# A change to a kernel

A Trainium2 kernel in raw Bass. Each change is traced through the code before it is run; then its result is given, and at the end why.

## The inputs

From the reference program:

~~~python
D_MODEL = 1024
BATCH = 1
SEQ = 512
DEPTH = 1
DEC_BATCH = 1
DEC_SEQ = 64
PAST_LEN = 128
CHUNK = 64
D_CONV = 1024
CONV_A_WIDTH = 3
N_HEADS = 8
HEAD_K = 128
HEAD_V = 128
QK_DIM = N_HEADS * HEAD_K
V_DIM = N_HEADS * HEAD_V
QKV_DIM = 2 * QK_DIM + V_DIM
CONV_QKV_WIDTH = 4
IN_DIM = 3 * D_CONV + QKV_DIM + V_DIM + 2 * N_HEADS + 2 * D_MODEL
N_GROUPS = 4
EXPERTS_PER_GROUP = 8
N_EXPERTS = N_GROUPS * EXPERTS_PER_GROUP
TOP_K = 2
D_EXPERT = 256
EPS = 1e-6
kernel_name = "hybrid_conv_gdn_hmoe_stream_step"
~~~

The reference program's inputs, by name, type and shape:

~~~text
x_prompt: float32 [1, 512, 1024]
x_sample: float32 [1, 64, 1024]
cache_conv_a: float32 [1, 1, 2, 1024]
cache_conv_qkv: float32 [1, 1, 3, 3072]
state_gdn: float32 [1, 1, 8, 128, 128]
norm1_g: float32 [1, 1024]
w_in: float32 [1, 1024, 9232]
conv_a_w: float32 [1, 3, 1024]
w_out_a: float32 [1, 1024, 1024]
conv_qkv_w: float32 [1, 4, 3072]
a_log: float32 [1, 8]
dt_bias: float32 [1, 8]
onorm_g: float32 [1, 128]
w_out_b: float32 [1, 1024, 1024]
w_o: float32 [1, 1024, 1024]
norm2_g: float32 [1, 1024]
w_router_group: float32 [1, 1024, 4]
b_router_group: float32 [1, 4]
w_router_expert: float32 [1, 1024, 32]
b_router_expert: float32 [1, 32]
w_gate: float32 [1, 32, 1024, 256]
w_up: float32 [1, 32, 1024, 256]
w_down: float32 [1, 32, 256, 1024]
final_g: float32 [1024]
~~~

## The kernel

This version passes the check below. Parts that the changes do not touch are left out, as marked.

~~~python
from contextlib import ExitStack
import numpy as np
import concourse.bass as bass
from concourse import mybir
F32 = mybir.dt.float32
F32R = mybir.dt.float32r
I32 = mybir.dt.int32
ALU = mybir.AluOpType
ACT = mybir.ActivationFunctionType
X = mybir.AxisListType.X
P = 128
D = 1024
KC = D // P
# ... lines 14 to 16 left out
UNITS = 5
# ... lines 18 to 55 left out
def encoder_layer(nc, A, O):
# ... lines 57 to 62 left out
    with top:
        def sem(name):
            return top.enter_context(nc.semaphore(name))
# ... lines 66 to 79 left out
        before = const[:, C_BEFORE:C_BEFORE + P]
# ... lines 81 to 88 left out
        small_sb = sb(top, "stats", [P, 64])
        epsq = small_sb[:, 60:62]
# ... lines 91 to 179 left out
        x2 = sb(a2, "x2", [P, UNITS, D])
# ... lines 181 to 197 left out
        g2row = sb(p3, "g2row", [P, D])
# ... lines 199 to 221 left out
        tn = sb(p3, "tn", [P, UNITS, D])
# ... lines 223 to 236 left out
        xb = [sb(p4, f"xb{k}", [P, D]) for k in range(2)]
# ... lines 238 to 259 left out
        x_square, x_root, x_recip, x_scaled = (sem(f"x_{s}") for s in ("square", "root", "recip", "scaled"))
# ... lines 261 to 381 left out
        def gdn_scalar(act, p, g):
# ... lines 383 to 396 left out
            if step == 2 and k == LAST - 1:
                act.wait_ge(s["t_turned"], n)
                w = level_units(k) * P
                act.activation(TT[:, 0:w], wideB[:, 0:w], ACT.Copy).then_inc(s["tt_set"], 1)
            c, step = chunk_at(p)
            if step == 1:
                act.wait_ge(s["tx_done"], 4 * g + c + 1)
                for j, u in enumerate(chunk_units(c)):
                    ins = act.activation(vr[:, U[u]], wideB[:, 512 + j * P:512 + (j + 1) * P], ACT.Copy,
                                         scale=st[:, ST_BRK + u:ST_BRK + u + 1])
# ... lines 407 to 562 left out
        def split_high(act, i, t):
            act.wait_ge(w_in[t % 3], 16 * (3 * i + t // 3 + 1))
            wait(act, proj_done, 2 * TILES * i + 2 * (t - 2))
            act.activation(whi[t % 3][:, :, :], wraw[t % 3][:, :, :], ACT.Copy).then_inc(w_high, 1)
# ... lines 567 to 573 left out
        def proj_scalar(act, p, i, last=False):
# ... lines 575 to 580 left out
            if part == PER - 1 and t < TC:
                act.wait_ge(proj_done, 2 * TILES * i + h + 1)
                src = proj[h % 3]
                if t in (TQ, TK, TV):
                    wait(act, conv_step, 12 * (i - 1) + 4 * (t - TQ) + 4)
                    wait(act, tail_kept, 2 * (i - 1) + 1)
                    for lo, count, first, stream in PIECES[hh]:
                        c = padded(first, stream, 3)
                        ins = act.activation(raw[:, t - TQ, c:c + count], src[:, lo:lo + count], ACT.Copy)
# ... lines 590 to 592 left out
                elif t in (TGA, TGB):
                    wait(act, gate_out, 32 * i)
                    ins = act.activation(gate[t - TGA][:, hh * HALF:(hh + 1) * HALF], src[:, 0:HALF], ACT.Tanh,
                                         scale=0.5)
                else:
                    wait(act, tail_kept, 2 * i)
                    wait(act, a_step, 3 * i)
                    for lo, count, first, stream in PIECES[hh]:
                        c = padded(first, stream, 2)
                        ins = act.activation(ubuf[:, c:c + count], src[:, lo:lo + count], ACT.Copy)
# ... lines 603 to 693 left out
        xT_added, o_back, x2_set, oT_zero = (sem("o_" + k) for k in ("added", "back", "x2", "zero"))
        sq_set, ss_set, wrg_set = (sem(k) for k in ("sq_set", "ss_set", "wrg_set"))
        n_names = "logits out scaled".split()
        nx = {k: sem("n_" + k) for k in n_names}
        p3_in, route, route_act, route_pe, zero_set, zero_out = (sem(k) for k in
                                                                 ("p3_in", "route", "route_act", "route_pe", "zero_set", "zero_out"))
# ... lines 700 to 713 left out
        def root_table(act, column):
            act.activation(small_sb[:, column:column + 1], epsq[:, 1:2], ACT.Sqrt)
# ... lines 716 to 721 left out
        def x_turned_tensor(pe, c):
            pe.wait_ge(x_scaled, c + 1)
# ... lines 724 to 752 left out
        def decays_scalar(act, part):
# ... lines 754 to 759 left out
            act.activation(row[:, 0, :], basb[:, :, 0:HEADS], ACT.Tanh, scale=0.5).then_inc(dec_act, 1)
            act.wait_ge(dec_dve, 3)
            act.activation(row[:, 3, :], row[:, 2, :], ACT.Exp, scale=-1.0).then_inc(dec_act, 1)
# ... lines 763 to 815 left out
        def rows_scalar(act):
            act.wait_ge(s["rows_turned"], 1)
            act.activation(rowt[:, :], small[0:2 * HEADS * UNITS, 128:256], ACT.Copy).then_inc(s["rows_kept"], 1)
# ... lines 819 to 843 left out
        def fill_scalar(act, p):
# ... lines 845 to 847 left out
            if p < YA_PARTS:
                j = 2 * p
                act.activation(xnh[:, j:j + 2, 0:TOK], ya[:, j:j + 2, :], ACT.Copy).then_inc(ya_high, 1)
# ... lines 851 to 853 left out
            if p in YB_AT:
# ... lines 855 to 857 left out
                act.activation(ybh[:, j, :], yb[:, j, :], ACT.Copy).then_inc(yb_high, 1)
# ... lines 859 to 901 left out
        def back_tensor(pe, q, k):
            n = q - 2 * KC
            pe.wait_ge(xT_added, n + 1)
            wait(pe, x2_set, n)
# ... lines 906 to 913 left out
            mm.then_inc(nx["logits"], 1)
# ... lines 915 to 926 left out
        def out_split_high(act, q, k):
# ... lines 928 to 935 left out
            act.activation(whi[w][:, :, :], wraw[w][:, :, :], ACT.Copy).then_inc(p2_high, 1)
# ... lines 937 to 941 left out
        def mix_high(act, q, k):
            m = q - KC
            act.wait_ge(m_sum, m + 1)
            act.activation(mh[:, at(m), :].rearrange("p a m -> p (a m)"), mix[k][:, :], ACT.Copy, scale=0.5)\
               .then_inc(m_high, 1)
        def x2_evict(act, q, k):
# ... lines 948 to 951 left out
            act.activation(x2[:, :, n * P:(n + 1) * P], wideA[:, 0:UW].rearrange("p (u m) -> p u m", m=P),
                           ACT.Copy).then_inc(x2_set, 1)
        def phase2_scalar(act):
            act.wait_ge(s["yb_set"], HEADS)
            act.activation(ybh[:, HEADS - 1, :], yb[:, HEADS - 1, :], ACT.Copy).then_inc(yb_high, 1)
# ... lines 957 to 974 left out
                if q == 3 * KC - 4:
                    weights_high(act, 0, 0, PART_A)
                if q == 3 * KC - 3:
                    weights_high(act, 0, 0, PART_B)
        def mix_a(dve, q):
            dve.wait_ge(g_in[q % 2], 16 * (q // 2 + 1))
            dve.wait_ge(y_done, 2 * q + 2)
            for hh in range(2):
                h = slice(hh * HALF, (hh + 1) * HALF)
                ins = dve.scalar_tensor_tensor(ya[:, q, h], gate[q % 2][:, h], 1.0, proj[(2 * q + hh) % 3][:, 0:HALF],
                                               ALU.add, ALU.mult)
            ins.then_inc(mixed, 1)
        def mix_b(dve, q, k):
            m = q - KC
            if isinstance(q, int):
                dve.wait_ge(g_in[k], 16 * (q // 2 + 1))
            else:
                dve.wait_ge(g_in[k], 8 * (q - k) + 16)
            dve.wait_ge(y_done, 2 * q + 2)
            for hh in range(2):
                h = slice(hh * HALF, (hh + 1) * HALF)
                ins = dve.scalar_tensor_tensor(mix[k][:, h], tg[k][:, h], 1.0, banks[k][hh][:, 0:HALF],
                                               ALU.add, ALU.mult)
            ins.then_inc(mixed, 1)
            dve.wait_ge(mixed, q + 1)
            dve.tensor_tensor(mix[k][:, :], mix[k][:, :], ya[:, at(m), :].rearrange("p a m -> p (a m)"), ALU.add)\
               .then_inc(m_sum, 1)
            dve.wait_ge(m_high, m + 1)
            dve.scalar_tensor_tensor(ml[:, at(m), :].rearrange("p a m -> p (a m)"), mix[k][:, :], 0.5,
                                     mh[:, at(m), :].bitcast(F32).rearrange("p a m -> p (a m)"),
                                     ALU.mult, ALU.subtract).then_inc(m_low, 1)
        def xT_add(dve, q, k):
            n = q - 2 * KC
            dve.wait_ge(g_in[k], 16 * (q // 2 + 1))
            dve.wait_ge(y_done, 2 * q + 2)
            wait(dve, nx["logits"], n - 1)
            for hh in range(2):
                h = slice(hh * HALF, (hh + 1) * HALF)
                ins = dve.tensor_tensor(oT[k][:, h], banks[k][hh][:, 0:HALF], xT[k][:, h], ALU.add)
            ins.then_inc(xT_added, 1)
        def ss_part(dve, q, k):
            n = q - 2 * KC
            dve.wait_ge(sq_set, n + 1)
            dve.tensor_reduce(ss[:, n, :], sqn[k][:, :].rearrange("p (u m) -> p u m", m=P), X, ALU.add)\
               .then_inc(ss_set, 1)
        def phase2_vector(dve):
            yb_low_part(dve, HEADS - 1)
            out_split_low(dve, KC + 1, 1)
            mix_b(dve, KC, 0)
            with dve.Fori(KC // 2 + 1, KC) as j:
                out_split_low(dve, 2 * j, 0)
                mix_b(dve, 2 * j - 1, 1)
                out_split_low(dve, 2 * j + 1, 1)
                mix_b(dve, 2 * j, 0)
            out_split_low(dve, 2 * KC, 0)
            mix_b(dve, 2 * KC - 1, 1)
            out_split_low(dve, 2 * KC + 1, 1)
            dve.wait_ge(p3_in, 48)
            dve.tensor_tensor(wrg[:, :, :], wr[:, :, :], g2col[:, :].unsqueeze(2).to_broadcast([P, KC, LOGITS]), ALU.mult)\
               .then_inc(wrg_set, 1)
            dve.wait_ge(oT_zero, 1)
            for q in range(2 * KC, 3 * KC):
                xT_add(dve, q, q % 2)
                if q + 2 < 3 * KC:
                    out_split_low(dve, q + 2, q % 2)
                if q < 3 * KC - 1:
                    ss_part(dve, q, q % 2)
                if q == 3 * KC - 4:
                    weights_low(dve, 0, 0, PART_A)
                if q == 3 * KC - 3:
                    weights_low(dve, 0, 0, PART_B)
            ss_part(dve, 3 * KC - 1, 1)
        def phase3_scalar(act):
            x2_evict(act, 3 * KC - 1, 1)
            act.wait_ge(nx["logits"], KC)
            act.wait_ge(oT_zero, 1)
            for hh in range(2):
                ins = act.activation(lgT[0:LOGITS, hh * HALF:(hh + 1) * HALF], wideB[0:LOGITS, 512 * hh:512 * hh + HALF],
                                     ACT.Copy)
            ins.then_inc(route_act, 1)
# ... lines 1055 to 1065 stand in the diff
            act.activation(small_sb[:, 55:56], epsq[:, 1:2], ACT.Silu)
            act.wait_ge(x_scaled, 2 * UNITS)
            act.wait_ge(nx["out"], 16)
            weights_high(act, 1, 1, PART_A)
            weights_high(act, 1, 1, PART_B)
        def phase3_tensor(pe):
            pe.wait_ge(route_act, 1)
            for c in range(UNITS):
                mm = pe.transpose(small[:, LOGITS * c:LOGITS * (c + 1)], lgT[0:LOGITS, U[c]], ident[0:LOGITS, 0:LOGITS])
            mm.then_inc(route_pe, 1)
            pe.wait_ge(route, R_PAIRS)
            E = EXPERTS
            pairs = r32[0][:, :, :].rearrange("p u e -> p (u e)")
            pe.matmul(proj[0][:, 0:UNITS * E], before, pairs, start=True, stop=False)
            for j in range(1, UNITS):
                pe.matmul(proj[0][:, E * j:E * UNITS], ones, pairs[:, 0:E * (UNITS - j)], start=False,
                          stop=(j == UNITS - 1))
            mm = pe.matmul(proj[1][:, 0:UNITS * E], ones, pairs, start=True, stop=True)
            mm.then_inc(route_pe, 1)
        def phase3_vector(dve):
            dve.wait_ge(ss_set, KC)
            dve.tensor_reduce(small_sb[:, 0:UNITS], ss[:, :, :].rearrange("p q u -> p u q"), X, ALU.add)\
               .then_inc(ss_set, 1)
            dve.wait_ge(x_root, 2 * UNITS)
            dve.reciprocal(small_sb[:, 16:16 + UNITS], small_sb[:, 8:8 + UNITS]).then_inc(x_recip, UNITS)
            dve.wait_ge(x_recip, 2 * UNITS)
            dve.wait_ge(route_pe, 1)
            chain = [0]
            def link(ins):
                chain[0] += 1
                ins.then_inc(route, 1)
                dve.wait_ge(route, chain[0])
            def over(ap, axis, shape):
                return ap.unsqueeze(axis).to_broadcast(shape)
            def first_largest(values, count, top_row, index_row, tmp, chosen):
                shape = [P, UNITS, count]
                iota = over(misc[:, M_IOTA:M_IOTA + count], 1, shape)
                link(dve.tensor_reduce(r5[:, top_row, :], values, X, ALU.max))
                link(dve.tensor_tensor(tmp, values, over(r5[:, top_row, :], 2, shape), ALU.is_equal))
                link(dve.scalar_tensor_tensor(tmp, tmp, -64.0, iota, ALU.mult, ALU.add))
                link(dve.tensor_reduce(r5[:, index_row, :], tmp, X, ALU.min))
                link(dve.scalar_tensor_tensor(chosen, iota, -64.0, over(r5[:, index_row, :], 2, shape),
                                              ALU.add, ALU.is_equal))
            n = GROUPS + EXPERTS
            link(dve.tensor_tensor(lg[:, :, :], small[:, 0:UNITS * n].rearrange("p (u n) -> p u n", n=n),
                                   over(small_sb[:, 16:16 + UNITS], 2, [P, UNITS, n]), ALU.mult))
            link(dve.tensor_tensor(lg[:, :, :], lg[:, :, :], over(misc[:, M_RBIAS:M_RBIAS + n], 1, [P, UNITS, n]),
                                   ALU.add))
            first_largest(lg[:, :, 0:GROUPS], GROUPS, 0, 1, r4[1][:, :, :], r4[0][:, :, :])
            link(dve.tensor_tensor(r4[0][:, :, :], r4[0][:, :, :],
                                   over(misc[:, M_VALID:M_VALID + UNITS], 2, [P, UNITS, GROUPS]), ALU.mult))
            shape4 = [P, UNITS, GROUPS, PER_GROUP]
            def grouped(t):
                return t.rearrange("p u (g e) -> p u g e", g=GROUPS)
            link(dve.tensor_tensor(grouped(r32[0][:, :, :]), grouped(lg[:, :, GROUPS:n]), over(r4[0][:, :, :], 3, shape4),
                                   ALU.mult))
            link(dve.tensor_reduce(r8[0][:, :, :], r32[0][:, :, :].rearrange("p u (g e) -> p u e g", g=GROUPS), X,
                                   ALU.add))
            first_largest(r8[0][:, :, :], PER_GROUP, 4, 5, r8[4][:, :, :], r8[1][:, :, :])
            link(dve.scalar_tensor_tensor(r8[2][:, :, :], r8[1][:, :, :], -3.0e38, r8[0][:, :, :], ALU.mult, ALU.add))
            first_largest(r8[2][:, :, :], PER_GROUP, 6, 7, r8[4][:, :, :], r8[3][:, :, :])
            for k, chosen in ((0, r8[1]), (1, r8[3])):
                link(dve.tensor_tensor(grouped(pair[:, k, :, :]), over(r4[0][:, :, :], 3, shape4),
                                       over(chosen[:, :, :], 2, shape4), ALU.mult))
            link(dve.tensor_tensor(r32[0][:, :, :], pair[:, 0, :, :], pair[:, 1, :, :], ALU.add))
            assert chain[0] == R_PAIRS, chain
            link(dve.tensor_tensor(r4[2][:, :, :], lg[:, :, 0:GROUPS], over(r5[:, 0, :], 2, [P, UNITS, GROUPS]),
# ... lines 1133 to 1138 stand in the diff
            shape = [P, UNITS, E]
            earlier = proj[0][:, 0:UNITS * E].rearrange("p (u e) -> p u e", e=E)
            total = ex[:, 0, :]
            link(dve.tensor_copy(rank0[:, :], earlier[:, :, 0]))
            for u in range(UNITS):
                ins = dve.tensor_scalar(pick0[:, u, :], misc[:, M_IOTA:M_IOTA + BR], rank0[:, u:u + 1], r32[0][:, u, 0:1],
                                        ALU.is_equal, ALU.mult)
            ins.then_inc(pick_set, 1)
            link(dve.tensor_reduce(total, proj[1][:, 0:UNITS * E].rearrange("p (u e) -> p e u", e=E), X, ALU.add))
            link(dve.tensor_tensor_scan(ex[:, 2, :], ones[:, 0:E], total, 0.0, ALU.mult, ALU.add))
            link(dve.tensor_tensor(ex[:, 2, :], ex[:, 2, :], total, ALU.subtract))
            link(dve.tensor_tensor(r32[1][:, :, :], earlier, over(ex[:, 2, :], 1, shape), ALU.add))
            link(dve.tensor_tensor(pick[:, :, :, :], pair[:, :, :, :], over(r32[1][:, :, :], 1, both), ALU.mult))
# ... lines 1152 to 1157 stand in the diff
            link(dve.tensor_copy(slot_x[:, :], ex[:, 4, :]))
            link(dve.tensor_scalar(ex[:, 1, :], total, float(BR), None, ALU.is_gt))
            for k in range(2, (TOK - 1) // BR + 1):
                link(dve.scalar_tensor_tensor(ex[:, 1, :], total, float(BR * k), ex[:, 1, :], ALU.is_gt, ALU.add))
            link(dve.tensor_tensor_scan(ex[:, 3, :], ones[:, 0:E], ex[:, 1, :], 0.0, ALU.mult, ALU.add))
            link(dve.tensor_copy(table[0:1, TB_COUNT:TB_COUNT + 1], ex[0:1, 3, E - 1:E]))
            link(dve.tensor_tensor(ex[:, 3, :], ex[:, 3, :], ex[:, 1, :], ALU.subtract))
            dve.wait_ge(route_act, 3)
            link(dve.tensor_reduce(r5[:, 2, :], r4[3][:, :, :], X, ALU.add))
            link(dve.scalar_tensor_tensor(r5[:, 3, :], r5[:, 9, :], 1.0, r5[:, 2, :], ALU.add, ALU.mult))
            link(dve.reciprocal(coef[:, 0, :], r5[:, 3, :]))
            link(dve.tensor_tensor(coef[:, 1, :], coef[:, 0, :], r5[:, 9, :], ALU.mult))
            iota_e = misc[:, M_IOTA:M_IOTA + E]
            link(dve.tensor_tensor(ex[:, 4, :], ex[:, 3, :], iota_e, ALU.subtract))
            link(dve.tensor_scalar(ex[:, 4, :], ex[:, 4, :], float(E - 1), float(BR), ALU.add, ALU.mult))
            link(dve.scalar_tensor_tensor(r32[1][:, :, :], earlier, float(BR), over(ex[:, 4, :], 1, shape),
                                          ALU.is_ge, ALU.mult))
            link(dve.tensor_tensor(r32[1][:, :, :], r32[1][:, :, :], earlier, ALU.add))
            link(dve.scalar_tensor_tensor(r32[1][:, :, :], over(iota_e, 1, shape), float(BR), r32[1][:, :, :],
                                          ALU.mult, ALU.add))
            link(dve.tensor_tensor(pick[:, :, :, :], pair[:, :, :, :], over(r32[1][:, :, :], 1, both), ALU.mult))
            link(dve.tensor_reduce(r5[:, 10:12, :], pick[:, :, :, :], X, ALU.add))
            link(dve.tensor_copy(slot_y[:, :].rearrange("p (k u) -> p k u", k=2), r5[:, 10:12, :]))
            one = [1, OVER, E]
            further = misc[0:1, M_IOTA:M_IOTA + OVER]
            link(dve.tensor_tensor(bt[0:1, 0, :, :], over(ex[0:1, 3, :], 1, one), over(further, 2, one), ALU.is_le))
            link(dve.tensor_reduce(brow[0:1, 0, :], bt[0:1, 0, :, :], X, ALU.add))
            link(dve.tensor_scalar(brow[0:1, 0, :], brow[0:1, 0, :], -1.0, None, ALU.add))
            link(dve.tensor_copy(table[0:1, TB_EXPERT:TB_EXPERT + OVER], brow[0:1, 0, :]))
            link(dve.tensor_tensor(bt[0:1, 1, :, :], over(misc[0:1, M_IOTA:M_IOTA + E], 1, one),
                                   over(brow[0:1, 0, :], 2, one), ALU.is_equal))
            link(dve.scalar_tensor_tensor(ex[0:1, 5, :], ex[0:1, 3, :], -float(BR), ex[0:1, 2, :], ALU.mult, ALU.add))
            link(dve.tensor_tensor(bt[0:1, 2, :, :], bt[0:1, 1, :, :], over(ex[0:1, 5, :], 1, one), ALU.mult))
            link(dve.tensor_reduce(brow[0:1, 1, :], bt[0:1, 2, :, :], X, ALU.add))
            link(dve.scalar_tensor_tensor(brow[0:1, 2, :], further, float(BR), brow[0:1, 1, :], ALU.mult, ALU.add))
            link(dve.tensor_scalar(brow[0:1, 2, :], brow[0:1, 2, :], float(BR), float(SLOTS), ALU.add, ALU.min))
            link(dve.tensor_copy(table[0:1, TB_ROW:TB_ROW + OVER], brow[0:1, 2, :]))
            assert chain[0] == ROUTE_STEPS, chain
        HIDDEN_AT, DOWN_AT = 9, 12
        def rows_turned(pe, b, k, arrived=None):
            pe.wait_ge(*(arrived or (e_x[k], 8 * (b - k) + 16 * k)))
            wait(pe, e_xl, b)
            v = xb[k][0:BR, :].rearrange("s (p c) -> s c p", c=KC)
            for c in range(KC):
                mm = pe.transpose(wideA[:, c * P:c * P + BR], v[:, c, :], ident[0:BR, 0:BR])
            mm.then_inc(e_xt, 1)
        def gate_up(pe, b, k, r, hidden=None, between=None):
            pe.wait_ge(e_lows[PART_A], b + 1)
            pe.wait_ge(e_xl, b + 1)
            wait(pe, e_hid, b - 1)
            for j in range(3 * KC):
                c, term = divmod(j, 3)
                if hidden and j == HIDDEN_AT:
                    hidden()
                if j == DOWN_AT:
                    if between:
                        between()
                    pe.wait_ge(e_lows[PART_B], b + 1)
                x = (xbh, xbl, xbh)[term][k][:, c, :]
                w = (ehi[k], ehi[k], elo[r])[term][:, 0:GU].rearrange("p (w c n) -> p w c n", w=2, c=KC)[:, :, c, :]
                mm = pe.matmul(proj[k][0:BR, :].rearrange("p (w n) -> p w n", w=2), x, w, start=(j == 0),
                               stop=(j == 3 * KC - 1))
            mm.then_inc(e_gu, 1)
        def hidden_turned(pe, b, k):
            pe.wait_ge(e_hid, b + 1)
            wait(pe, e_hl, b)
            v = hid[k][0:BR, :].rearrange("s (p c) -> s c p", c=2)
            for c in range(2):
                mm = pe.transpose(proj[2][:, c * BR:(c + 1) * BR], v[:, c, :], ident[0:BR, 0:BR])
            mm.then_inc(e_ht, 1)
        def down(pe, b, k, r):
            pe.wait_ge(e_hl, b + 1)
            pe.wait_ge(e_lows[PART_D], b + 1)
            wait(pe, e_y, b)
            for n in range(2):
                for j in range(6):
                    c, term = divmod(j, 3)
                    x = (hth, htl, hth)[term][k][:, c, :]
                    w = (ehi[k], ehi[k], elo[r])[term][:, GU + c * D + 512 * n:GU + c * D + 512 * (n + 1)]
                    mm = pe.matmul(wideB[0:BR, 512 * n:512 * (n + 1)], x, w, start=(j == 0), stop=(j == 5))
# ... lines 1238 to 1256 left out
        def first_rows(pe):
            pe.wait_ge(pick_set, 1)
            pe.wait_ge(x_scaled, 2 * UNITS)
            for c in range(KC):
                for u in range(UNITS):
                    v = tn[:, u, :].rearrange("s (p c) -> s c p", c=KC)
# ... lines 1263 to 1288 left out
        def weights_high(act, b, r, part, arrived=None):
# ... lines 1290 to 1303 left out
            act.activation(part_of(ehi[k], part), part_of(eraw[r], part), ACT.Copy).then_inc(e_highs[part], 1)
# ... lines 1305 to 1311 left out
        def rows_high(act, b, k):
            act.wait_ge(e_xt, b + 1)
            act.activation(xbh[k][:, :, :], turned_rows, ACT.Copy).then_inc(e_xh, 1)
# ... lines 1315 to 1322 left out
        def hidden_high(act, b, k):
            act.wait_ge(e_ht, b + 1)
            act.activation(hth[k][:, :, :], turned_hidden, ACT.Copy).then_inc(e_hh, 1)
        def y_copy(act, b, k, stored=None):
# ... lines 1327 to 1331 left out
            act.activation(yout[k][0:BR, :], wideB[0:BR, :], ACT.Copy).then_inc(e_y, 1)
# ... lines 1333 to 1387 left out
        def phase4_vector(dve):
# ... lines 1389 to 1405 left out
            dve.tensor_copy(small_sb[0:1, 59:60], epsq[0:1, 1:2]).then_inc(o_kept, 1)
        def phase5_scalar(act):
            root_table(act, 58)
            for c in range(UNITS):
# ... lines 1410 to 1412 left out
                act.activation(fsq[r, :], fx[c][r, :], ACT.Square, accum_out=small_sb[r, c:c + 1]).then_inc(x_square, 1)
                act.wait_ge(x_square, UNITS + c + 1)
                act.activation(small_sb[r, 8 + c:9 + c], small_sb[r, c:c + 1], ACT.Sqrt, scale=1.0 / D,
# ... lines 1416 to 1419 left out
        def y_final(act, c):
            act.wait_ge(x_scaled, 2 * UNITS + c + 1)
            act.dma_start(O["y"][c * P:c * P + frames(c).stop, :], fx[c][frames(c), :]).then_inc(f_out, 16)
        def normed(dve, c):
            r = frames(c)
            dve.wait_ge(x_root, 2 * UNITS + c + 1)
            dve.reciprocal(small_sb[r, 16 + c:17 + c], small_sb[r, 8 + c:9 + c]).then_inc(x_recip, 1)
            dve.wait_ge(x_recip, 2 * UNITS + c + 1)
            dve.scalar_tensor_tensor(fx[c][r, :], fx[c][r, :], small_sb[r, 16 + c:17 + c], fgrow[r, :], ALU.mult,
                                     ALU.mult).then_inc(x_scaled, 1)
        def phase5_vector(dve):
            dve.wait_ge(p3_in, 16 * (UNITS + 4))
# ... lines 1432 to 1466 left out
        def _(sp):
# ... lines 1468 to 1541 left out
            sp.dma_start(wr[:, :, :], A["w_router"]).then_inc(p3_in, 16)
            sp.dma_start(g2col[:, :], A["g2col"]).then_inc(p3_in, 16)
            xT_load(2 * KC + 1, 1)
            sp.dma_start(g2row[:, :], A["g2row"]).then_inc(p3_in, 16)
# ... lines 1546 to 1549 left out
            sp.wait_ge(x2_set, 8)
            sp.dma_start(scr_x2.rearrange("(c p) d -> p c d", p=P), x2[:, :, :]).then_inc(nx["out"], 16)
# ... lines 1552 to 1560 left out
                if not (isinstance(b, int) and b + RING >= EXPERTS):
                    sp.wait_ge(e_gu, b + 1)
                    gate_up_load(b + RING, r, e_w[r])
            for b in range(RING):
                expert_loads(b, b)
            with sp.Fori(1, EXPERTS // RING - 1) as i:
                for r in range(RING):
                    expert_loads(RING * i + r, r)
            expert_loads(EXPERTS - RING, 0)
            y_store(EXPERTS - 4, 0)
            sp.wait_ge(e_dn, EXPERTS - 3)
            for c in range(UNITS):
                rows = frames(c).stop
                sp.dma_start(fx[c][0:rows, :], scr_x2[c * P:c * P + rows, :]).then_inc(p3_in, 16)
            sp.dma_start(fgrow[:, :], A["final_row"]).then_inc(p3_in, 16)
            for b in range(EXPERTS - 3, EXPERTS):
                y_store(b, b % 2)
            def further(j):
                e = sp.value_load(table[0:1, at(j + TB_EXPERT)], min_val=0, max_val=EXPERTS - 1)
                r = sp.value_load(table[0:1, at(j + TB_ROW)], min_val=0, max_val=SLOTS)
                sp.wait_ge(e_y, j + EXPERTS)
                sp.dma_start(xb[0][0:BR, :], scr_rows[at(r, BR), :]).then_inc(e_w[FURTHER], 16)
                gate_up_load(e, FURTHER, e_w[FURTHER])
                down_load(e, FURTHER, e_w[FURTHER])
                sp.wait_ge(e_y, j + (EXPERTS + 1))
                sp.dma_start(scr_y[at((j + EXPERTS) * BR, BR), :], yout[0][0:BR, :]).then_inc(e_out[0], 16)
            further_blocks(sp, further)
            sp.wait_ge(f_out, 16 * UNITS)
            sp.wait_ge(s["s_out"], 32 * HEADS)
            sp.wait_ge(tails_out, 16)
        @block.gpsimd
        def _(pool):
            pool.memset(epsq[:, 0:1], EPS * P)
            pool.memset(epsq[:, 1:2], EPS).then_inc(zeroed, 1)
            pool.wait_ge(zeroed, 1)
            pool.memset(xin[4][STREAM:P, :], 0.0).then_inc(zeroed, 1)
            pool.wait_ge(zeroed, 2)
            pool.memset(zero[:, :], 0.0).then_inc(zero_set, 1)
            pool.wait_ge(zero_set, 1)
            pool.wait_ge(x_scaled, UNITS)
            pool.memset(raw[:, :, 0:3], 0.0)
            pool.memset(ubuf[:, 0:2], 0.0)
            pool.memset(sq[0:16, TOK:UW], 0.0)
            pool.memset(sil[:, :, TOK:UW], 0.0).then_inc(zeroed, 1)
            pool.wait_ge(par_in, 16 * 3)
            proj_pool(pool, 0)
            tails_pool(pool, 0, 0)
            tails_pool(pool, 0, 1)
            pool.wait_ge(dec_dve, DEC_STEPS)
            pool.wait_ge(dec_act, DEC_ACTS)
            pool.wait_ge(s["rows_out"], 16)
            row_load(pool, 0)
            proj_pool(pool, 1)
            gdn_pool(pool, 0)
            tails_pool(pool, 1, 0)
            tails_pool(pool, 1, 1)
            with pool.Fori(2, HEADS) as i:
                proj_pool(pool, i)
                gdn_pool(pool, i - 1)
                tails_pool(pool, i, 0)
                tails_pool(pool, i, 1)
            gdn_pool(pool, HEADS - 1, last=True)
            pool.wait_ge(tail_kept, 2 * HEADS)
            pool.dma_start(O["tails"], tails[:, :, :]).then_inc(tails_out, 16)
            pool.wait_ge(s["s_out"], 32 * HEADS)
            pool.wait_ge(tails_out, 16)
            def first_experts(b, gate=None):
                for piece, load in enumerate((gate_in, up_in, down_in)):
                    if gate:
                        pool.wait_ge(gate[0], gate[1] + gate[2] * piece)
                    load(pool, b, b, first_in[b])
            pool.wait_ge(s["yb_set"], HEADS)
            first_experts(1, (mixed, KC + 2, 1))
            first_experts(2, (mixed, KC + 5, 1))
            pool.wait_ge(y_done, 4 * KC)
            pool.wait_ge(m_low, KC)
            pool.memset(lgT[0:LOGITS, TOK:UW], 0.0)
            pool.memset(oT[0][:, TOK:UW], 0.0)
            pool.memset(oT[1][:, TOK:UW], 0.0).then_inc(oT_zero, 1)
            first_experts(0, (y_done, 4 * KC + 2, 2))
# ... lines 1641 to 1656 stand in the diff
                        bass.IndirectOffsetOnAxis(slot_row[0:rows, k * UNITS + c:k * UNITS + c + 1], axis=0),
                        tn[0:rows, c, :], None).then_inc(spread_rows, 16)
            pool.wait_ge(spread_rows, 16 * 2 * UNITS)
            def rows_in(b):
                k = b % 2
                wait(pool, e_xt, b - 1)
                pool.indirect_dma_start(
                    xb[k][0:BR, :], None, scr_rows[0:SLOTS, :],
                    bass.IndirectOffsetOnAxis(slot_x[0:BR, b:b + 1], axis=0),
                    bounds_check=SLOTS - 1, oob_is_err=False).then_inc(e_x[k], 16)
            pool.wait_ge(route, R_PLACES + 3)
            pool.wait_ge(oT_zero, 3)
            for b in range(1, 3):
                rows_in(b)
            for b in range(EXPERTS):
                if b + 3 < EXPERTS:
                    rows_in(b + 3)
            pool.wait_ge(route, ROUTE_STEPS)
            pool.wait_ge(e_out[0], 8 * EXPERTS)
            pool.wait_ge(e_out[1], 8 * EXPERTS)
            pool.wait_ge(o_kept, 1)
            pool.wait_ge(zero_out, 16 * (OVER + 1))
            for c in range(UNITS):
                rows = frames(c).stop
                for k in range(2):
                    pool.indirect_dma_start(
                        fy[k][c][0:rows, :], None, scr_y[:, :],
                        bass.IndirectOffsetOnAxis(slot_y[0:rows, k * UNITS + c:k * UNITS + c + 1], axis=0))\
                        .then_inc(pool_in[c], 16)
        @block.scalar
        def _(act):
            act.wait_ge(zeroed, 1)
            root_table(act, 56)
            for c in range(UNITS + 2):
                if c < UNITS:
                    act.wait_ge(x_in[c], 16)
                    if c == 4:
                        act.wait_ge(zeroed, 2)
                    wait(act, x_square, c)
                    act.activation(sqx[:, :], xin[c][:, :], ACT.Square, accum_out=small_sb[:, c:c + 1])\
                       .then_inc(x_square, 1)
                    act.wait_ge(x_square, c + 1)
                    act.activation(small_sb[:, 8 + c:9 + c], small_sb[:, c:c + 1], ACT.Sqrt, scale=1.0 / D,
                                   bias=epsq[:, 1:2]).then_inc(x_root, 1)
                if c > 1:
                    act.wait_ge(x_turned, c - 1)
                    act.activation(xnh[:, :, (c - 2) * P:(c - 1) * P], wide(c)[:, :].rearrange("p (k m) -> p k m", k=KC),
                                   ACT.Copy).then_inc(x_high, 1)
                if c == 3:
                    split_high(act, 0, 0)
            split_high(act, 0, 1)
            act.wait_ge(par_in, 16 * 3)
            act.activation(w16h[:, :, :], w16[:, :, :], ACT.Copy).then_inc(ba_w, 1)
            act.wait_ge(zeroed, 3)
            act.wait_ge(ba_w, 2)
            for p in range(POS):
                proj_scalar(act, p, 0)
                if DECAY_AT.get(p) is not None:
                    decays_scalar(act, DECAY_AT[p])
                if p == ROWS_AT:
                    rows_scalar(act)
            act.wait_ge(zero_out, 16)
            for p in range(POS):
                both_scalar(act, p, 1, 0)
            with act.Fori(2, HEADS - 1) as i:
                for p in range(POS):
                    both_scalar(act, p, i, i - 1)
            for p in range(POS):
                both_scalar(act, p, HEADS - 1, HEADS - 2, last=True)
            for p in range(POS):
                if p == 0:
                    fill_scalar(act, p)
                gdn_scalar(act, p, HEADS - 1)
                if p > 0:
                    fill_scalar(act, p)
            phase2_scalar(act)
            phase3_scalar(act)
            phase4_scalar(act)
            phase5_scalar(act)
        @block.vector
        def _(dve):
            for c in range(UNITS + 2):
                if c < UNITS:
                    dve.wait_ge(x_root, c + 1)
                    dve.reciprocal(small_sb[:, 16 + c:17 + c], small_sb[:, 8 + c:9 + c]).then_inc(x_recip, 1)
                    dve.wait_ge(x_recip, c + 1)
                    if c == 0:
                        dve.wait_ge(g1_in, 16)
                    dve.scalar_tensor_tensor(xin[c][:, :], xin[c][:, :], small_sb[:, 16 + c:17 + c], g1row[:, :],
                                             ALU.mult, ALU.mult).then_inc(x_scaled, 1)
# ... lines 1747 to 1825 left out
def kernel(x_prompt, x_sample, cache_conv_a, cache_conv_qkv, state_gdn, norm1_g, w_in, conv_a_w, w_out_a,
# ... lines 1827 to 1849 left out
    arrays = {
# ... lines 1851 to 1860 left out
        "g2row": spread(norm2_g[0]),
# ... lines 1862 to 1884 left out
~~~

## The check

Each version is built for the chip and then run in the instruction-level simulator with its race detector on. The run must end, and the outputs must be finite and agree with the reference within bounds. A version can fail by a data race, a semaphore race, a deadlock, NaN or inf, wrong values, a read of memory that it has not written, or a refusal by the build. The simulator fills memory that was never written with NaN and refuses most reads of bytes that still belong to an earlier tile.

## Change 1, to the kernel above

~~~diff
--- before.py
+++ after.py
@@ -1055,11 +1055,6 @@
             act.wait_ge(ss_set, KC + 1)
             act.activation(small_sb[:, 8:8 + UNITS], small_sb[:, 0:UNITS], ACT.Sqrt, scale=1.0 / D, bias=epsq[:, 1:2])\
                .then_inc(x_root, UNITS)
-            act.wait_ge(x_recip, 2 * UNITS)
-            act.wait_ge(x2_set, KC)
-            for c in range(UNITS):
-                act.activation(tn[:, c, :], x2[:, c, :], ACT.Copy, scale=small_sb[:, 16 + c:17 + c])\
-                   .then_inc(nx["scaled"], 1)
             act.wait_ge(route, R_GAP)
             act.activation(r4[3][:, :, :], r4[2][:, :, :], ACT.Exp).then_inc(route_act, 1)
             act.activation(r5[:, 9, :], r5[:, 8, :], ACT.Exp).then_inc(route_act, 1)
@@ -1133,6 +1128,12 @@
                                    ALU.subtract))
             link(dve.tensor_tensor(r5[:, 8, :], r5[:, 6, :], r5[:, 4, :], ALU.subtract))
             assert chain[0] == R_GAP, chain
+            def normed_unit(c):
+                dve.scalar_tensor_tensor(tn[:, c, :], x2[:, c, :], small_sb[:, 16 + c:17 + c], g2row[:, :],
+                                         ALU.mult, ALU.mult).then_inc(x_scaled, 1)
+            dve.wait_ge(x2_set, KC)
+            for c in range(2):
+                normed_unit(c)
             dve.wait_ge(route_pe, 2)
             E = EXPERTS
             both = [P, 2, UNITS, E]
@@ -1152,6 +1153,8 @@
             link(dve.tensor_reduce(r5[:, 10:12, :], pick[:, :, :, :], X, ALU.add))
             link(dve.tensor_copy(slot_row[:, :].rearrange("p (k u) -> p k u", k=2), r5[:, 10:12, :]))
             assert chain[0] == R_PLACES, chain
+            for c in range(2, UNITS):
+                normed_unit(c)
             place = misc[:, M_PLACE:M_PLACE + 1]
             link(dve.tensor_scalar(ex[:, 4, :], total, place, 4.0 * SLOTS, ALU.is_le, ALU.mult))
             link(dve.scalar_tensor_tensor(ex[:, 4, :], ex[:, 2, :], place, ex[:, 4, :], ALU.add, ALU.add))
@@ -1641,16 +1644,12 @@
             pool.wait_ge(y_done, 6 * KC)
             pool.wait_ge(ss_set, KC)
             first_experts(3)
-            pool.wait_ge(p3_in, 48)
-            for c in range(UNITS):
-                pool.wait_ge(nx["scaled"], c + 1)
-                pool.tensor_tensor(tn[:, c, :], tn[:, c, :], g2row[:, :], ALU.mult).then_inc(x_scaled, 1)
-            pool.wait_ge(x_scaled, 2 * UNITS)
             for k in range(2):
                 pool.memset(xb[k][:, :], 0.0).then_inc(oT_zero, 1)
             pool.wait_ge(route, R_PLACES)
             for c in range(UNITS):
                 rows = frames(c).stop
+                pool.wait_ge(x_scaled, UNITS + c + 1)
                 for k in range(2):
                     pool.indirect_dma_start(
                         scr_rows[0:SLOTS, :],
~~~

### Trace

1. The diff, hunk by hunk.
 - ScalarE, phase 3: loses the waits `x_recip` 2*UNITS and `x2_set` KC, and the five Copies x2 to `tn` that raised `nx["scaled"]`.
 - VectorE, after the R_GAP assert: gains `normed_unit(c)` (reads x2, `small_sb[:, 16+c]`, `g2row`; writes `tn`; raises `x_scaled`), a wait `x2_set` KC, and units 0 and 1.
 - VectorE, after the R_PLACES assert: units 2, 3 and 4.
 - GpSimd: loses `p3_in` 48, five `nx["scaled"]` waits, five multiplies and `x_scaled` 2*UNITS; gains `x_scaled` UNITS+c+1 before each scatter pair.

2. The new instruction. `scalar_tensor_tensor(tn[:, c, :], x2[:, c, :], small_sb[:, 16+c:17+c], g2row[:, :], ALU.mult, ALU.mult)` has the argument form of `normed` in phase 5. All shapes are [128, 1024] with a [128, 1] scalar. Every operand starts at partition 0, so the two-SBUF-input hang that the Trainium skill's VectorE page describes, which needs inputs starting in different quadrants, cannot arise. No operand is in PSUM. Legal.

3. Who writes `g2row` before VectorE reads it? SP loads `wr`, `g2col` and `g2row`, each +16 on `p3_in`. Could another load fill the 48? `phase5_vector` waits 16*(UNITS+4) = 144. The visible phase 5 loads give 5*16 + 16 = 96, and 144 - 96 = 48, exactly these three. VectorE already executes `dve.wait_ge(p3_in, 48)` in `phase2_vector`, so the wait removed on GpSimd has a counterpart on the new reader.

4. Who writes the scalar? VectorE writes `small_sb[:, 16:21]` with `.then_inc(x_recip, UNITS)`. The first phase contributed 5, so the value becomes 10, and `dve.wait_ge(x_recip, 2 * UNITS)` follows at once. The DRAIN warning about same-engine read-after-write is met by this semaphore wait. The next writer of these columns is VectorE in phase 5, after phase 4, and `x_root` 2*UNITS+c+1 comes between.

5. Who writes x2? `x2_evict` on ScalarE writes one column block per n and raises `x2_set`. Eight increments, KC = 8. The last one is the first line of `phase3_scalar`. `dve.wait_ge(x2_set, KC)` precedes unit 0. Closed for all five units.

6. Is x2 overwritten before unit 4 reads it? Buffers of phase 4 may share its space; the layout lines are left out. ScalarE waits `x_scaled` 2*UNITS and `nx["out"]` 16 before `weights_high(act, 1, 1, PART_A)`. The value 10 now means that all VectorE reads of x2 completed, so that gate is at least as strong about x2 as before. The SP store from x2 keeps its own count.

7. `x_scaled` by hand. Phase 1: five VectorE increments, value 5. Unit 0 gives 6, unit 1 gives 7, units 2 to 4 give 8, 9 and 10. Phase 5 starts at 11, matching `2 * UNITS + c + 1`. Could GpSimd's wait for UNITS+c+1 be met by another engine's increment? The producer is now VectorE alone, and the PSUM page calls its queue strict FIFO. For c = 0 the wait is 6, for c = 2 it is 8, for c = 4 it is 10; each names the unit that the scatter reads, `tn[0:rows, c, :]`. A DMA issued after the wait reads finished data.

8. Does the PE still see whole data? `first_rows` waits `pick_set` 1 and `x_scaled` 2*UNITS before reading all `tn[:, u, :]`. Value 10 covers unit 4. Closed.

9. Is there a cycle? ScalarE waits R_GAP, performs the two Exps (`route_act` 3), then Silu, and only then waits `x_scaled` 10. VectorE before unit 4 needs: `x2_set` 8 (ScalarE, already past), and `route_pe` 2 (PE, which needs only R_PAIRS, reached before R_GAP). VectorE's `route_act` 3 wait stands after unit 4 and its producer stands before ScalarE's `x_scaled` wait. GpSimd waits R_PLACES, then `x_scaled` up to 10; VectorE waits for nothing from GpSimd in between. The graph is acyclic.

10. `route` counts. `normed_unit` does not call `link`, so both asserts hold. The preceding `link` has already waited for its step, and `tn` is not an operand of the route chain. Results of units 0 and 1 are consumed by no VectorE line.

11. ScalarE without the `x_recip` wait: after the Sqrt it goes straight to `act.wait_ge(route, R_GAP)`. The Exp inputs `r4[2]` and `r5[:, 8]` are published by that count. Reaching R_GAP implies that VectorE passed its reciprocal, so later ScalarE writes to columns 8+c in phase 5 cannot meet that read.

12. First write of `tn`: could the new writer arrive before former users of those bytes? The old writer had `nx["logits"]` KC, `oT_zero` 1, `ss_set` KC+1 and `x2_set` KC behind it. VectorE has `route_pe` 1, which follows `route_act` 1, which ScalarE raises after waiting logits KC and `oT_zero` 1; and VectorE waited `x_root` 10, which follows `ss_set` KC+1. The same events are behind it.

13. GpSimd's memset of `xb[k]` moves earlier. Formerly it followed `x_scaled` 10, hence logits KC and all `tn` scaling. Now only `y_done` 6*KC and `ss_set` KC precede it. Which bytes could `xb` share?
 - With x2: the SP store reads x2, and the old GpSimd code did not wait `nx["out"]` either, so that sharing would have raced before.
 - With `tn` or `g2row`: `tn` is read by the scatters after the memset, so it must be disjoint; `g2row` belongs to the same stack `p3`.
 - With the residual buffers `oT` or with `wrg`: the last logits matmuls can still be reading after `ss_set` 8. Sharing there would be a race.
 The allocation lines are left out, so sharing with `oT` or `wrg` is neither shown nor excluded. No printed line establishes a fault.

14. Later use of `xb`. `rows_in(1)` and `rows_in(2)` follow `pool.wait_ge(oT_zero, 3)`: 1 from the `oT` memset plus 2 from `xb`. The other side's waits are unchanged. The scatters into `scr_rows` still follow R_PLACES for `slot_row`, and `spread_rows` still totals 16*2*5 before any gather.

15. Values. Old: (x2*s) rounded, then times g. New: the same two multiplies in fp32 in the same order. Routing takes its logits from `lg`, not `tn`, so the choices do not move. `nx["scaled"]` is left without visible producer or waiter.

16. Weighing. Operands, counts and progress all close. The riskiest new accesses are the VectorE reads of x2 and `g2row`, closed by `dve.wait_ge(x2_set, KC)` and the earlier `dve.wait_ge(p3_in, 48)`. The residual doubt is the earlier `xb` memset against a hidden overlap with phase 2 buffers, which would appear as a data race. The forecast is that the version passes.

Verdict before the run: it passes the check (chance of passing: 82 in 100).

### Result

The version read memory that it had not written, or went out of bounds.

~~~text
RuntimeError: Attempt to read data for sbuf tensor g2row (id: 95) accessed memory that's potentially conflicting with
  - xb1 (line 67, 
~~~

## Trying a fix

The message says that a read of `g2row` (id 95) met bytes that conflict with `xb1`. Line 67 belongs to `xb1`, and the rest of the list is cut. `xb1` is `xb[1]` of stack `p4`; `g2row` is in `p3`, so the two share bytes. Formerly GpSimd multiplied by `g2row` itself and waited `x_scaled` 2*UNITS before `pool.memset(xb[k][:, :], 0.0)`. The change removed both. The memsets now need only `y_done` 6*KC and `ss_set` KC, while VectorE still has to read `g2row` in `normed_unit`. Step 13 dismissed this pair. The memsets need all five units behind them. Placed after the scatter loop, whose last wait is `x_scaled` 10, they keep the new per-unit release of the scatters; restoring the full wait in front would remove it.

~~~diff
--- before.py
+++ after.py
@@ -1645,6 +1645,4 @@
             pool.wait_ge(ss_set, KC)
             first_experts(3)
-            for k in range(2):
-                pool.memset(xb[k][:, :], 0.0).then_inc(oT_zero, 1)
             pool.wait_ge(route, R_PLACES)
             for c in range(UNITS):
@@ -1656,4 +1654,6 @@
                         bass.IndirectOffsetOnAxis(slot_row[0:rows, k * UNITS + c:k * UNITS + c + 1], axis=0),
                         tn[0:rows, c, :], None).then_inc(spread_rows, 16)
+            for k in range(2):
+                pool.memset(xb[k][:, :], 0.0).then_inc(oT_zero, 1)
             pool.wait_ge(spread_rows, 16 * 2 * UNITS)
             def rows_in(b):
~~~

GpSimd passes `x_scaled` 10 before either memset, so every read of `g2row` is complete. `oT_zero` still reaches 3 before `rows_in(1)`, and no count changes. The memsets may run while scatters read `tn` and `slot_row`. Sharing with `tn` would already have spoiled the passing version, whose memsets stood between scaling and scatter. A hidden waiter on `oT_zero` or another hidden overlap from the moved scaling remains the risk, and it looks small. Chance of passing: 88 in 100.

The patched version passed the check.

The run confirms that the memsets placed behind `x_scaled` 10 pass the check; the patched version was not run on a chip. The patch cures the fault and keeps the per-unit release of the scatters. It gives up the early memsets, which now also follow R_PLACES and the issue of the scatters. A full `x_scaled` wait before them would order them too. In the try, "so the two share bytes" does not follow from the two stacks; the message shows the sharing.

## Why change 1 failed

The rule is that bytes may be rewritten only after every read of their old value, by another engine or by a DMA, has completed. Before the change, GpSimd's own wait for `x_scaled` 2*UNITS supplied that order; no wait that the change left in front of the memsets covers VectorE's reads. On a chip (not run) the missing order is equally real: engines synchronise only through semaphores, as the Trainium skill's overview states, and a memset that lands first zeroes the shared bytes of the gain, giving wrong `tn`.

The trace in hindsight. Step 13 reached the right lines and dismissed the right pair: "`g2row` belongs to the same stack `p3`". That says nothing about `xb`, which is printed as `sb(p4, f"xb{k}", [P, D])`, while `g2row` is `sb(p3, "g2row", [P, D])`. Of these two `p3` buffers, disjointness from `xb` was shown for `tn` only, through the scatters after the memset, and was then lent to `g2row`.

The printed code gave the warning: after its own multiplies the old GpSimd code never read `g2row` again, and the removed `x_scaled` 2*UNITS wait stood directly before the memset. The different stacks left reuse open. The exact addresses are not printed, but the lost order is.

Step 3 asked who fills `g2row` and not who overwrites it. Step 16 then ranked the VectorE reads as closed by waits that only cover the producers: the evictions into x2 and the load of `g2row`. The doubt in step 13 over `oT` and `wrg` has no support in the message; the patched version's memsets again follow `x_scaled` 10, and with it logits KC.

To carry over. When a read moves to another engine and its completion wait is deleted, list the writes that stood behind that wait. For each one, ask whether it may reuse the bytes of the buffer whose read moved; a buffer of a later phase's stack is the likely case. Where it may, another wait has to put the write after the moved read.
